# A change to a kernel

A Trainium2 kernel in Tile for eight cores. Each change is traced through the code before it is run; then its result is given, and at the end why.

## The inputs

From the reference program:

~~~python
D_MODEL = 1024
BATCH = 1
SEQ = 512
DEPTH = 1
N_MEM = 256
GDN_HEADS = 8
GDN_DK = 128
GDN_DV = 128
GDN_KW = GDN_HEADS * GDN_DK
GDN_VW = GDN_HEADS * GDN_DV
SHORT_CONV = 4
CHUNK = 64
CONV_CH = D_MODEL
CONV_WIDTH = 31
XATTN_HEADS = 4
XATTN_HD = D_MODEL // XATTN_HEADS
D_FF = 2816
QKV_W = 2 * GDN_KW + GDN_VW
IN_SIZES = (QKV_W, GDN_VW, GDN_HEADS, GDN_HEADS, 2 * CONV_CH, 2 * D_MODEL)
IN_WIDTH = QKV_W + GDN_VW + 2 * GDN_HEADS + 2 * CONV_CH + 2 * D_MODEL
DN_ALPHA = (2 * DEPTH) ** 0.25
DN_BETA = (8 * DEPTH) ** -0.25
LN_EPS = 1e-5
RMS_EPS = 1e-6
kernel_name = "hybrid_gdn_conformer_deepnorm_block"
_first_inputs = setup_float32
_narrow_inputs = setup_float32
~~~

The reference program's inputs, by name, type and shape, before any split over the cores:

~~~text
x: bfloat16 [1, 512, 1024]
mem: bfloat16 [1, 256, 1024]
ffn1_wg: bfloat16 [1, 1024, 2816]
ffn1_wu: bfloat16 [1, 1024, 2816]
ffn1_wd: bfloat16 [1, 2816, 1024]
ln1_g: bfloat16 [1, 1024]
ln1_b: bfloat16 [1, 1024]
w_in: bfloat16 [1, 1024, 8208]
gdn_conv_qkv: bfloat16 [1, 4, 3072]
gdn_a_log: bfloat16 [1, 8]
gdn_dt_bias: bfloat16 [1, 8]
gdn_norm_g: bfloat16 [1, 128]
w_gdn_out: bfloat16 [1, 1024, 1024]
conv_dw_w: bfloat16 [1, 31, 1024]
conv_dw_b: bfloat16 [1, 1024]
conv_ln_g: bfloat16 [1, 1024]
conv_ln_b: bfloat16 [1, 1024]
w_conv_out: bfloat16 [1, 1024, 1024]
b_conv_out: bfloat16 [1, 1024]
w_mix_out: bfloat16 [1, 1024, 1024]
ln2_g: bfloat16 [1, 1024]
ln2_b: bfloat16 [1, 1024]
w_xq: bfloat16 [1, 1024, 1024]
w_xkv: bfloat16 [1, 1024, 2048]
w_xo: bfloat16 [1, 1024, 1024]
ln3_g: bfloat16 [1, 1024]
ln3_b: bfloat16 [1, 1024]
ffn2_wg: bfloat16 [1, 1024, 2816]
ffn2_wu: bfloat16 [1, 1024, 2816]
ffn2_wd: bfloat16 [1, 2816, 1024]
ln4_g: bfloat16 [1, 1024]
ln4_b: bfloat16 [1, 1024]
~~~

## The kernel

This version passes the check below. Parts that the changes do not touch are left out, as marked.

~~~python
import concourse.bass as bass
from concourse import mybir
BF = mybir.dt.bfloat16
F32 = mybir.dt.float32
AF = mybir.ActivationFunctionType
ALU = mybir.AluOpType
AX = mybir.AxisListType
G8 = [list(range(8))]
ALPHA = 2.0 ** 0.25
A_HI = 1.1875
A_LO = ALPHA - A_HI
ALL = ("core_a", "core_b", "hbm")
H4 = ("core_a", "core_b")
SET_EL = "natural_log_exp_and_others"
SET_SI = "silu_and_others"
def input_shard_spec():
    return {
        "mem": (None, "hbm", None),
        "ffn1_wg": (None, None, ALL),
        "ffn1_wu": (None, None, ALL),
        "ffn1_wd": (None, ALL, None),
        "ffn2_wg": (None, None, ALL),
# ... lines 23 to 31 left out
def kernel(tc, ins, outs):
    nc = tc.nc
    out = outs[0]
    V, S, P, T = nc.vector, nc.scalar, nc.gpsimd, nc.tensor
    sp = nc.sync.partition_id()
    vp = nc.vector.partition_id()
    with tc.sbuf_pool(name="c", bufs=1) as cp, tc.sbuf_pool(name="s", bufs=1) as sb, \
            tc.psum_pool(name="p", bufs=1) as pp:
        def mm(o, l, r, st=True, en=True):
            T.matmul(o, l, r, start=st, stop=en, skip_group_check=True)
        def ps(name, w=512, tag="ps", bufs=6):
            return pp.tile([128, w], F32, name=name, tag=tag, bufs=bufs)
        def sbt(shape, dt, name, tag=None, bufs=1):
            return sb.tile(shape, dt, name=name, tag=tag or name, bufs=bufs)
        def after(load, ins_, why):
            tc.add_manual_dep(load.ins, ins_.ins.name,
                              mybir.DependencyInfo(mybir.DependencyClass.Sync, mybir.DependencyReason.DATA),
                              reason=why)
        gate = {"on": None, "hist": [], "depth": 0}
        def D(out, in_):
            i = nc.sync.dma_start(out=out, in_=in_)
            if gate["on"] is not None:
                after(i, gate["on"], "gate")
            if gate["depth"]:
                h = gate["hist"]
                if len(h) >= gate["depth"]:
                    after(i, h[-gate["depth"]], "depth")
                h.append(i)
            return i
        zw = cp.tile([128, 512], BF, name="zw")
        V.memset(zw[:], 0.0)
        ident = cp.tile([128, 128], BF, name="ident")
        P.memset(ident[:], 0.0)
        P.affine_select(out=ident[:], in_=ident[:], compare_op=ALU.not_equal, fill=1.0, base=0,
                        pattern=[[-1, 128]], channel_multiplier=1)
        wq_ = ps("warm", tag="acc", bufs=2)
        for _ in range(7):
# ... lines 69 to 78 left out
            def gu(h):
                D(out=wg[:, 2 * h:2 * h + 2, :], in_=gs[:, 2 * h:2 * h + 2, :])
                D(out=wu[:, 2 * h:2 * h + 2, :], in_=us[:, 2 * h:2 * h + 2, :])
            def dn():
                for j, n_ in ((0, 128), (1, 128), (2, 96)):
                    D(out=wd[:n_, j, :], in_=wds[128 * j:128 * j + n_, :])
# ... lines 85 to 90 left out
        rowsA = cp.tile([128, 128], BF, name="rowsA")
        rowsB = cp.tile([16, 128], BF, name="rowsB")
        V.memset(rowsA[:], 0.0)
        col = {}
        off = 0
        for n in ("ln1_g", "ln1_b", "conv_ln_g", "conv_ln_b", "b_conv_out", "ln2_g", "ln2_b",
                  "ln3_g", "ln3_b", "ln4_g", "ln4_b"):
            D(out=rowsA[off:off + 8, :], in_=ins[n][0].rearrange("(c p) -> c p", p=128))
            col[n] = off
            off += 8
        for n in ("conv_dw_b", "gdn_norm_g"):
            D(out=rowsA[off:off + 1, :], in_=ins[n][0:1, :])
            col[n] = off
            off += 1
        D(out=rowsA[off:off + 31, :], in_=ins["conv_dw_w"][0])
        col["dw"] = off
        off += 31
        for j in range(3):
            D(out=rowsB[4 * j:4 * j + 4, :], in_=ins["gdn_conv_qkv"][0][:, bass.ds(sp * 128 + 1024 * j, 128)])
        ad = cp.tile([1, 2], BF, name="ad")
        D(out=ad[:, 0:1], in_=ins["gdn_a_log"][:, :])
        D(out=ad[:, 1:2], in_=ins["gdn_dt_bias"][:, :])
        apre = sbt([128, 8192], BF, "apre", tag="D16")
        mem = apre[:, 0:1024]
        D(out=mem, in_=ins["mem"][0])
        aw = sbt([128, 4, 2048], BF, "aw", tag="B16")
        wxq = aw[:, 0, :].rearrange("p (k n) -> p k n", k=8)
        wxk = aw[:, 1, :].rearrange("p (k n) -> p k n", k=8)
        wxv = aw[:, 2, :].rearrange("p (k n) -> p k n", k=8)
# ... lines 120 to 124 left out
        for h in range(2):
            k4 = slice(4 * h, 4 * h + 4)
            D(out=wxk[:, k4, :], in_=kvs[:, k4, bass.ds(hoff, 256)])
        for h in range(2):
            k4 = slice(4 * h, 4 * h + 4)
            D(out=wxv[:, k4, :], in_=kvs[:, k4, bass.ds(hoff + 1024, 256)])
        for h in range(2):
            k4 = slice(4 * h, 4 * h + 4)
            D(out=wxq[:, k4, :], in_=xqs[:, k4, :])
        for h in range(2):
            D(out=wxo[:, h, :], in_=xos[:, h, :])
        wv = ins["w_in"][0].rearrange("(k p) n -> p k n", p=128)
        win = {}
        winall = sbt([128, 8, 8, 128], BF, "winall", tag="C16")
        wab = sbt([128, 8, 16], BF, "wab")
        woff = {"k": 1024, "q": 0, "v": 2048, "lin": 4112, "gate": 5136, "ga": 6160, "gc": 7184, "z": 3072}
        def load_win(n):
            win[n] = winall[:, len(win), :, :]
            for h in range(2):
                k4 = slice(4 * h, 4 * h + 4)
                D(out=win[n][:, k4, :], in_=wv[:, k4, bass.ds(sp * 128 + woff[n], 128)])
        load_win("k")
        D(out=wab[:], in_=wv[:, :, 4096:4112])
        load_win("q")
        load_win("v")
        def load_sq(n, tag):
            w = sbt([128, 8, 1024], BF, n, tag=tag)
            src = ins[n][0].rearrange("(k p) n -> p k n", p=128)
            for k in range(8):
                D(out=w[:, k, :], in_=src[:, k, :])
            return w
        ones = cp.tile([128, 128], BF, name="ones")
        V.memset(ones[:], 1.0)
        id2 = cp.tile([2, 2], F32, name="id2")
        V.tensor_copy(id2[:], ident[0:2, 0:2])
        identh = cp.tile([128, 128], BF, name="identh")
        V.tensor_scalar(out=identh[:], in0=ident[:], scalar1=0.5, scalar2=None, op0=ALU.mult)
        idah = cp.tile([128, 128], BF, name="idah")
        V.tensor_scalar(out=idah[:], in0=ident[:], scalar1=A_HI, scalar2=None, op0=ALU.mult)
        idal = cp.tile([128, 128], BF, name="idal")
        V.tensor_scalar(out=idal[:], in0=ident[:], scalar1=A_LO, scalar2=None, op0=ALU.mult)
        inv1024 = cp.tile([128, 128], BF, name="inv1024")
        V.memset(inv1024[:], 1.0 / 1024)
        inv128 = cp.tile([128, 128], BF, name="inv128")
        V.memset(inv128[:], 1.0 / 128)
        c128 = cp.tile([128, 128], BF, name="c128")
        V.memset(c128[:], 128.0)
        eps = cp.tile([128, 4], F32, name="eps")
# ... lines 173 to 176 left out
        def tri(name, dt, op, cm=1):
            t_ = cp.tile([128, 128], dt, name=name)
            P.memset(t_[:], 1.0)
            P.affine_select(out=t_[:], in_=t_[:], compare_op=op, fill=0.0, base=0,
                            pattern=[[-cm, 128]], channel_multiplier=cm)
            return t_
        xT = sbt([128, 8, 512], BF, "xT", tag="bigX")
        Fm = ((0, 128), (1, 128), (2, 96))
        def ffn_gu(n, w, rhs, pre=None):
            wg, wu, _ = w
            g = [ps(f"{n}g{j}") for j in range(3)]
            u = [ps(f"{n}u{j}") for j in range(3)]
            for k in range(8):
                if pre:
                    pre(k)
                for j, m in Fm:
                    mm(g[j][:m, :], wg[:, k, 128 * j:128 * j + m], rhs(k), k == 0, k == 7)
                    mm(u[j][:m, :], wu[:, k, 128 * j:128 * j + m], rhs(k), k == 0, k == 7)
            hT = sbt([128, 3, 512], BF, n + "hT", tag="hT")
            for j, m in Fm:
                sg = sbt([128, 512], BF, f"{n}sg{j}", tag="sg", bufs=2)
                S.activation(sg[:m, :], g[j][:m, :], AF.Silu)
                V.tensor_tensor(out=hT[:m, j, :], in0=sg[:m, :], in1=u[j][:m, :], op=ALU.mult)
            return hT
        def xpre(c):
            q = ps(f"xt{c}", tag="acc", bufs=2)
            for t in range(4):
                mm(q[:, 128 * t:128 * t + 128], xin[:, t, 128 * c:128 * c + 128], ident[:])
            V.tensor_copy(xT[:, c, 0:256], q[:, 0:256])
            S.copy(xT[:, c, 256:512], q[:, 256:512])
# ... lines 207 to 209 left out
        colA = cp.tile([128, 128], F32, name="colA")
        colB = cp.tile([128, 12], F32, name="colB")
        adc = cp.tile([128, 2], F32, name="adc")
        dg4 = cp.tile([128, 12, 128], BF, name="dg4")
        dg31 = cp.tile([128, 31, 128], BF, name="dg31")
        full = {}
        def params():
            q = ps("parq", tag="acc", bufs=2)
            mm(q[:, 0:128], rowsA[:], ident[:])
            mm(q[:, 128:140], rowsB[0:12, :], ident[0:12, 0:12])
            mm(q[:, 140:142], ones[0:1, :], ad[:])
            V.tensor_copy(colA[:], q[:, 0:128])
            V.tensor_copy(colB[:], q[:, 128:140])
            V.tensor_copy(adc[:], q[:, 140:142])
        def expand(n):
            t_ = cp.tile([128, 8, 64], BF, name="full_" + n)
            P.tensor_copy(t_[:], colA[:, col[n]:col[n] + 8].unsqueeze(2).to_broadcast([128, 8, 64]))
            full[n] = t_
        def ffn_out(n, w, hT, res, mid=None, post=None):
            wd = w[2]
            R = [sbt([128, 8, 128], BF, f"{n}R{j}", tag=f"R{j}") for j in range(4)]
            acc = ps(n + "acc", tag="acc", bufs=2)
            mm(acc[:], idah[:], res[:].rearrange("p c t -> p (c t)"), True, False)
            mm(acc[:], idal[:], res[:].rearrange("p c t -> p (c t)"), False, False)
            st = sbt([128, 8, 2, 64], BF, n + "xbs", tag="xbs")
            stp = ps(n + "stp", tag="acc", bufs=2)
            with tc.collective(replica_groups=G8, shared_outs=[r[:] for r in R], sems=4) as cc:
                for j in range(4):
                    pj = sbt([128, 8, 2, 64], BF, f"{n}P{j}", tag=f"P{j}")
                    for cj in range(2):
                        c = 2 * j + cj
                        o = ps(f"{n}o{c}")
                        for kk, m in Fm:
                            mm(o[:], wd[:m, kk, 128 * c:128 * c + 128], hT[:m, kk, :], kk == 0, kk == 2)
                        ov = o[:].rearrange("p (s t) -> p s t", s=8)
                        if cj:
                            V.tensor_copy(pj[:, :, cj, :], ov)
                        else:
                            S.copy(pj[:, :, cj, :], ov)
                    cc.remote_dma_broadcast_einops(R[j][:], pj[:].rearrange("p s c t -> p s (c t)"),
                                                   remote_sem=cc.sems[j], rearrange="R p S f -> S p R f")
                trig = cc.last_trigger
                if post:
                    post(trig)
                for j in range(4):
                    cc.wait_inc(cc.sems[j], 16, acquire=[R[j][:]])
                    for r in range(8):
                        mm(acc[:, 128 * j:128 * j + 128], identh[:], R[j][:, r, :], False, j == 3 and r == 7)
                    stats_piece(n, acc, st, stp, j)
            return acc, st, stp
        def stats_piece(n, acc, st, stp, j, w=2):
            a = acc[:, 64 * w * j:64 * w * (j + 1)].rearrange("p (c t) -> p c t", c=w)
            V.tensor_copy(st[:, w * j:w * j + w, 0, :], a)
            S.activation(st[:, w * j:w * j + w, 1, :], a, AF.Square)
            for c in range(w * j, w * j + w):
                mm(stp[:, 0:128], inv1024[:], st[:, c, :, :], c == 0, c == 7)
        def norm(n, x, stp, g, b, tag="x_b", halves=2, emit=None):
            mean = sbt([128, 64], F32, n + "mean", tag="mean")
            m2 = sbt([128, 64], F32, n + "m2", tag="m2")
            rs = sbt([128, 64], BF, n + "rs", tag="rs")
            V.tensor_copy(mean[:], stp[:, 0:64])
            S.activation(m2[:], stp[:, 0:64], AF.Square)
            V.tensor_tensor(out=m2[:], in0=stp[:, 64:128], in1=m2[:], op=ALU.subtract)
            V.tensor_scalar(out=m2[:], in0=m2[:], scalar1=0.0, scalar2=None, op0=ALU.max)
            S.activation(m2[:], m2[:], AF.Ln, bias=eps[:, 2:3])
            S.activation(rs[:], m2[:], AF.Exp, scale=-0.5)
            xc = sbt([128, 8, 64], BF, n + "xc", tag="xc")
            V.tensor_tensor(out=xc[:], in0=x, in1=mean[:].unsqueeze(1).to_broadcast([128, 8, 64]), op=ALU.subtract)
            V.tensor_tensor(out=xc[:], in0=xc[:], in1=full[g][:], op=ALU.mult)
            y = sbt([128, 8, 64], BF, n + "yb", tag=tag, bufs=2)
            w = 8 // halves
            for h in range(halves):
                c = slice(w * h, w * h + w)
                V.tensor_tensor(out=y[:, c, :], in0=xc[:, c, :], in1=rs[:].unsqueeze(1).to_broadcast([128, w, 64]),
                                op=ALU.mult)
                V.tensor_tensor(out=y[:, c, :], in0=y[:, c, :], in1=full[b][:, c, :], op=ALU.add)
                if emit:
                    emit(h, y)
            return y
        def norm_gather(n, acc, stp, g, b, tag):
            d = sbt([128, 2, 8, 256], BF, n + "all", tag=tag)
            with tc.collective(replica_groups=G8, shared_outs=[d[:, 0], d[:, 1]], sems=2) as cc:
                def emit(h, y):
                    cc.remote_dma_broadcast_einops(
                        d[:, h], y[:, 4 * h:4 * h + 4, :].rearrange("p c t -> p (c t)"),
                        remote_sem=cc.sems[h], repeat="R p f -> S p R f")
                y = norm(n, acc[:].rearrange("p (c t) -> p c t", c=8), stp, g, b, emit=emit)
                trig = cc.last_trigger
                for h in range(2):
                    cc.wait_inc(cc.sems[h], 16, acquire=[d[:, h]])
            dv = d[:].rearrange("p h r (k t) -> p h r k t", k=4)
            return y, (lambda k: dv[:, k // 4, :, k % 4, :]), trig
        Gl = sbt([128, 8, 128], BF, "Gl")
        VOl = sbt([128, 1024], BF, "VOl")
        def attn_pre():
            memT = apre[:, 1024:2048].rearrange("p (c t) -> p c t", c=8)
            for h in range(2):
                q = ps(f"memT{h}")
                for c in range(4):
                    mm(q[:, 128 * c:128 * c + 128], mem[:, 512 * h + 128 * c:512 * h + 128 * c + 128], ident[:])
                S.copy(memT[:, 4 * h:4 * h + 4, :], q[:].rearrange("p (c t) -> p c t", c=4))
            kv = apre[:, 2048:2560].rearrange("p (c t) -> p c t", c=4)
            q = ps("kvps")
            for i in range(4):
                w = wxk if i < 2 else wxv
                for k in range(8):
                    mm(q[:, 128 * i:128 * i + 128], w[:, k, 128 * (i % 2):128 * (i % 2) + 128], memT[:, k, :],
                       k == 0, k == 7)
            V.tensor_copy(kv, q[:].rearrange("p (c t) -> p c t", c=4))
            wqT = apre[:, 4096:6144].rearrange("p (d t) -> p d t", d=2)
            for d in range(2):
                for h in range(2):
                    q = ps(f"wqT{d}{h}")
                    for c in range(4):
                        mm(q[:, 128 * c:128 * c + 128], wxq[:, 4 * h + c, 128 * d:128 * d + 128], ident[:])
                    if h:
                        S.copy(wqT[:, d, 512 * h:512 * h + 512], q[:])
                    else:
                        V.tensor_copy(wqT[:, d, 512 * h:512 * h + 512], q[:])
            for h in range(2):
                q = ps(f"Gp{h}")
                for c in range(4):
                    for d in range(2):
                        mm(q[:, 128 * c:128 * c + 128], wqT[:, d, 512 * h + 128 * c:512 * h + 128 * c + 128],
                           kv[:, d, :], d == 0, d == 1)
                S.copy(Gl[:, 4 * h:4 * h + 4, :], q[:].rearrange("p (c t) -> p c t", c=4))
            for h in range(2):
                q = ps(f"VOp{h}")
                for d in range(2):
                    mm(q[:], kv[:, 2 + d, :], wxo[:, d, 512 * h:512 * h + 512], d == 0, d == 1)
                V.tensor_copy(VOl[:, 512 * h:512 * h + 512], q[:])
        def post1(trig):
            gate["on"] = trig
            load_win("gate")
            load_win("lin")
            S.preload_act_table_set(SET_EL)
        params()
        for n in ("ln1_g", "ln1_b"):
            expand(n)
        acc1, _, stp1 = ffn_out("ffn1", w1, h1, xres, post=post1)
        x1b, X1, trig1 = norm_gather("ln1", acc1, stp1, "ln1_g", "ln1_b", "bigX")
        attn_pre()
        tri32 = tri("tri32", F32, ALU.is_ge, cm=-1)
        for i in range(12):
            V.tensor_scalar(out=dg4[:, i, :], in0=ident[:], scalar1=colB[:, i:i + 1], scalar2=None, op0=ALU.mult)
        triu = tri("triu", BF, ALU.is_ge, cm=-1)
        strict = tri("strict", BF, ALU.is_gt, cm=1)
        lm = []
        prev = ident[:]
        for l in range(7):
            s2 = 2 << l
            if s2 == 128:
                b2 = ones[:]
            else:
                b_ = cp.tile([128, 128 // s2, s2], BF, name=f"blk{l}", tag=f"blk{l % 2}")
                P.memset(b_[:], 1.0)
                P.affine_select(out=b_[:], in_=b_[:], compare_op=ALU.is_ge, fill=0.0, base=0,
                                pattern=[[-s2, 128 // s2], [0, s2]], channel_multiplier=1)
                P.affine_select(out=b_[:], in_=b_[:], compare_op=ALU.is_ge, fill=0.0, base=s2 - 1,
                                pattern=[[s2, 128 // s2], [0, s2]], channel_multiplier=-1)
                b2 = b_[:].rearrange("p a b -> p (a b)")
            m_ = cp.tile([128, 128], BF, name=f"lm{l}")
            P.tensor_tensor(out=m_[:], in0=b2, in1=prev, op=ALU.subtract)
            P.tensor_tensor(out=m_[:], in0=m_[:], in1=strict[:], op=ALU.mult)
            lm.append(m_)
            prev = b2
        for i in range(31):
            P.tensor_scalar(out=dg31[:, i, :], in0=identh[:],
                            scalar1=colA[:, col["dw"] + i:col["dw"] + i + 1], scalar2=None, op0=ALU.mult)
        for n in ("conv_ln_g", "conv_ln_b", "b_conv_out", "ln2_g", "ln2_b", "ln3_g", "ln3_b", "ln4_g", "ln4_b"):
            expand(n)
# ... lines 381 to 388 left out
        Gall = sbt([128, 2, 8, 512], BF, "Gall", tag="G16")
        VOall = sbt([128, 2, 8, 512], BF, "VOall", tag="A16")
# ... lines 391 to 394 left out
        fill = {}
        def gather2(dst, src, s0):
            for h in range(2):
                cc.remote_dma_broadcast_einops(dst[:, h], src[:, 512 * h:512 * h + 512], remote_sem=cc.sems[s0 + h],
                                               repeat="R p f -> S p R f")
        def a2a(n):
            i = names.index(n)
            cc.remote_dma_broadcast_einops(rx[n][:], fill[n][:].rearrange("p (s t) -> p s t", s=8),
                                           remote_sem=cc.sems[i], rearrange="R p S f -> S p R f")
        def proj(n):
            q = ps("pj_" + n)
            for k in range(8):
                mm(q[:], win[n][:, k, :], X1(k), k == 0, k == 7)
            return q
# ... lines 409 to 413 left out
        sil = {}
        def conv4(n, j, func):
            q = ps("cv_" + n)
            for i in range(4):
                mm(q[:], dg4[:, 4 * j + i, :], pads[n][:, 1 + i:513 + i], i == 0, i == 3)
            sil[n] = sbt([128, 512], BF, "sil_" + n)
            S.activation(sil[n][:], q[:], func)
        q = proj("k")
        S.copy(pads["k"][:, 4:260], q[:, 0:256])
        V.tensor_copy(pads["k"][:, 260:516], q[:, 256:512])
# ... lines 424 to 437 left out
        S.copy(pads["q"][:, 4:260], q[:, 0:256])
        V.tensor_copy(pads["q"][:, 260:516], q[:, 256:512])
        conv4("q", 0, AF.Silu)
        S.preload_act_table_set(SET_EL)
        ab = sbt([128, 4, 2], F32, "ab")
        V.tensor_scalar(out=ab[:, :, 0:1], in0=abv[:, :, 0:1], scalar1=adc[:, 1:2], scalar2=None, op0=ALU.add)
        V.tensor_scalar(out=ab[:, :, 1:2], in0=abv[:, :, 1:2], scalar1=-1.0, scalar2=None, op0=ALU.mult)
        abn = sbt([128, 4, 2], F32, "abn")
        V.tensor_scalar(out=abn[:], in0=ab[:], scalar1=-1.0, scalar2=None, op0=ALU.mult)
        V.tensor_tensor(out=abn[:], in0=abn[:], in1=ab[:], op=ALU.max)
        S.activation(abn[:], abn[:], AF.Exp, scale=-1.0)
        S.activation(abn[:], abn[:], AF.Ln, bias=eps[:, 3:4])
        V.tensor_scalar(out=ab[:], in0=ab[:], scalar1=0.0, scalar2=None, op0=ALU.max)
        V.tensor_tensor(out=ab[:], in0=ab[:], in1=abn[:], op=ALU.add)
        ea = sbt([128, 1], F32, "ea")
        S.activation(ea[:], adc[:, 0:1], AF.Exp)
        gt = sbt([128, 4], F32, "gt")
        V.tensor_scalar(out=gt[:], in0=ab[:, :, 0], scalar1=ea[:], scalar2=-1.0, op0=ALU.mult, op1=ALU.mult)
        gbc = sbt([128, 4, 128], F32, "gbc", tag="P2")
        V.tensor_copy(gbc[:], gt[:].unsqueeze(2).to_broadcast([128, 4, 128]))
        beta = sbt([128, 4], F32, "beta")
        S.activation(beta[:], ab[:, :, 1], AF.Exp, scale=-1.0)
        gcp = ps("gcp")
        mm(gcp[:, 0:4], tri32[:], gt[:])
        gc = sbt([128, 4], F32, "gc")
        V.tensor_copy(gc[:], gcp[:, 0:4])
        GC = ps("GC", tag="acc", bufs=2)
# ... lines 465 to 468 left out
        for n in ("k", "q"):
            sq = sbt([128, 512], BF, "sq_" + n, tag="sq", bufs=2)
            V.tensor_tensor(out=sq[:], in0=sil[n][:], in1=sil[n][:], op=ALU.mult)
            q = ps("l2_" + n)
            mm(q[:], (ones if n == "k" else c128)[:], sq[:])
            rr = sbt([128, 512], F32, "rr_" + n, tag="R3")
            S.activation(rr[:], q[:], AF.Ln, bias=eps[:, 0:1] if n == "k" else eps[:, 1:2])
            rb = sbt([128, 512], BF, "rb_" + n, tag="rb", bufs=2)
            S.activation(rb[:], rr[:], AF.Exp, scale=-0.5)
            nrm[n] = sbt([128, 512], BF, "nrm_" + n)
            V.tensor_tensor(out=nrm[n][:], in0=sil[n][:], in1=rb[:], op=ALU.mult)
        kn, qn = nrm["k"], nrm["q"]
        dd = sbt([128, 4, 128], F32, "dd", tag="P0")
        V.tensor_tensor(out=dd[:], in0=GCv, in1=gc[:].unsqueeze(2).to_broadcast([128, 4, 128]), op=ALU.subtract)
        d1 = sbt([128, 4, 128], F32, "d1", tag="P1")
        V.scalar_tensor_tensor(out=d1[:], in0=dd[:], scalar=0.0,
                               in1=ab[:, :, 1:2].to_broadcast([128, 4, 128]), op0=ALU.max, op1=ALU.add)
        E1 = sbt([128, 4, 128], BF, "E1")
        S.activation(E1[:], d1[:], AF.Exp, scale=-1.0)
        KK = ps("KK")
        for t in range(4):
            c_ = slice(128 * t, 128 * t + 128)
            mm(KK[:, c_], kn[:, c_], kn[:, c_])
        M = sbt([128, 4, 128], BF, "M")
        V.tensor_tensor(out=M[:], in0=KK[:].rearrange("p (t c) -> p t c", t=4), in1=E1[:], op=ALU.mult)
        def mlevel(l):
            t_ = sbt([128, 4, 128], BF, f"M{l}", tag="Ml", bufs=5)
            e = V if l < 2 else P
            e.tensor_tensor(out=t_[:], in0=M[:], in1=lm[l][:].unsqueeze(1).to_broadcast([128, 4, 128]), op=ALU.mult)
            return t_
# ... lines 499 to 501 left out
        V.tensor_tensor(out=Tt[:], in0=idb, in1=Ml[0][:], op=ALU.subtract)
# ... lines 503 to 505 left out
        U = sbt([128, 4, 128], BF, "U0", tag="Uu", bufs=2)
        V.tensor_tensor(out=U[:], in0=idb, in1=q[:].rearrange("p (t c) -> p t c", t=4), op=ALU.subtract)
        for l in range(2, 7):
            Ml.append(mlevel(l))
        for l in range(1, 7):
            U2 = sbt([128, 4, 128], BF, f"U{l}", tag="Uu", bufs=2)
            T2 = sbt([128, 4, 128], BF, f"T{l}", tag="Tt", bufs=2) if l < 6 else None
            Y = sbt([128, 4, 128], BF, f"Ys{l}", tag="Ys", bufs=2)
# ... lines 514 to 548 left out
        d2 = sbt([128, 4, 128], F32, "d2", tag="P3")
        V.tensor_scalar(out=d2[:], in0=dd[:], scalar1=0.0, scalar2=None, op0=ALU.min)
        E2 = sbt([128, 4, 128], BF, "E2")
        S.activation(E2[:], d2[:], AF.Exp)
        egb = sbt([128, 512], BF, "egb", tag="egb")
        S.activation(egb[:], GC[:], AF.Exp)
        gl = sbt([128, 4], F32, "gl")
        V.tensor_copy(gl[:], GCv[:, :, 127])
        egl = sbt([128, 4], F32, "egl")
        S.activation(egl[:], gl[:], AF.Exp)
        edec = sbt([128, 4], F32, "edec")
        V.tensor_tensor(out=edec[:], in0=gl[:], in1=gc[:], op=ALU.subtract)
        S.activation(edec[:], edec[:], AF.Exp)
        bg = sbt([128, 4], F32, "bg")
        S.activation(bg[:], gc[:], AF.Exp)
        V.tensor_tensor(out=bg[:], in0=bg[:], in1=beta[:], op=ALU.mult)
        q = proj("v")
        V.tensor_copy(pads["v"][:, 4:516], q[:])
        conv4("v", 2, AF.Silu)
        P.tensor_tensor(out=E2[:], in0=E2[:], in1=triu[:].unsqueeze(1).to_broadcast([128, 4, 128]), op=ALU.mult)
        qg = sbt([128, 512], BF, "qg")
        V.tensor_tensor(out=qg[:], in0=qn[:], in1=egb[:], op=ALU.mult)
        KQ = ps("KQ")
# ... lines 572 to 575 left out
        V.tensor_tensor(out=aT[:], in0=KQ[:].rearrange("p (t c) -> p t c", t=4), in1=E2[:], op=ALU.mult)
# ... lines 577 to 583 left out
        V.tensor_tensor(out=vk[:, :, 1, :], in0=kv4, in1=bg[:].unsqueeze(2).to_broadcast([128, 4, 128]), op=ALU.mult)
        V.tensor_tensor(out=kdec[:], in0=kv4, in1=edec[:].unsqueeze(2).to_broadcast([128, 4, 128]), op=ALU.mult)
# ... lines 586 to 589 left out
        V.tensor_tensor(out=vk[:, :, 0, :], in0=vtok[:].rearrange("p (t d) -> p t d", t=4),
                        in1=beta[:].unsqueeze(2).to_broadcast([128, 4, 128]), op=ALU.mult)
        eglI = sbt([128, 4, 128], BF, "eglI")
        P.tensor_tensor(out=eglI[:], in0=idb, in1=egl[:].unsqueeze(2).to_broadcast([128, 4, 128]), op=ALU.mult)
# ... lines 594 to 605 left out
        AT = sbt([128, 4, 128], BF, "AT", tag="sil_q")
        V.tensor_tensor(out=AT[:, 0:3, :], in0=eglI[:, 0:3, :],
                        in1=qA[:, 0:384].rearrange("p (t c) -> p t c", t=3), op=ALU.subtract)
# ... lines 609 to 612 left out
        V.tensor_tensor(out=Qp[:], in0=qg[:].rearrange("p (t c) -> p t c", t=4),
                        in1=qQ[:].rearrange("p (t c) -> p t c", t=4), op=ALU.subtract)
# ... lines 615 to 629 left out
        def sig(n):
            q = proj(n)
            t_ = sbt([128, 512], BF, "sig_" + n)
            S.activation(t_[:], q[:], AF.Tanh, scale=0.5)
            return t_
        cpad = sbt([128, 544], BF, "cpad")
        V.memset(cpad[:, 0:32], 0.0)
        gt_ = sig("gate")
        q = proj("lin")
        V.scalar_tensor_tensor(out=cpad[:, 32:544], in0=gt_[:], scalar=1.0, in1=q[:], op0=ALU.add, op1=ALU.mult)
# ... lines 640 to 643 left out
        S.activation(fill["c"][:], q[:], AF.Identity, bias=colA[:, col["conv_dw_b"]:col["conv_dw_b"] + 1])
        a2a("c")
        trigc = cc.last_trigger
        gather2(Gall, Gl[:].rearrange("p k m -> p (k m)"), 4)
        fill["ga"] = sig("ga")
        V.tensor_scalar(out=fill["ga"][:], in0=fill["ga"][:], scalar1=0.5, scalar2=0.5, op0=ALU.mult, op1=ALU.add)
        a2a("ga")
        fill["gc"] = sig("gc")
        V.tensor_scalar(out=fill["gc"][:], in0=fill["gc"][:], scalar1=0.5, scalar2=0.5, op0=ALU.mult, op1=ALU.add)
        a2a("gc")
        wmx = load_sq("w_mix_out", "C16")
        q = proj("z")
        zz = sbt([128, 512], BF, "zz")
        S.activation(zz[:], q[:], AF.Silu)
        V.tensor_scalar(out=zz[:], in0=zz[:], scalar1=colA[:, col["gdn_norm_g"]:col["gdn_norm_g"] + 1],
                        scalar2=None, op0=ALU.mult)
        cc.wait_inc(cc.sems[0], 16, acquire=[rx["c"][:]])
# ... lines 661 to 664 left out
            mm(stpc[:, 0:64], inv1024[:], rx["c"][:, c, :], c == 0, c == 7)
        for c in range(8):
            mm(stpc[:, 64:128], inv1024[:], sq[:, c, :], c == 0, c == 7)
        S.preload_act_table_set(SET_EL)
        cy = norm("lnc", rx["c"][:], stpc, "conv_ln_g", "conv_ln_b", tag="cy", halves=1)
        cs = sbt([128, 8, 64], BF, "cs", tag="sil_k")
        S.activation(cs[:], cy[:], AF.Silu)
        def dense(o, w, a):
            for c in range(8):
                for k in range(8):
                    mm(o[:, 64 * c:64 * c + 64], w[:, k, 128 * c:128 * c + 128], a[:, k, :], False,
                       c == 7 and k == 7)
        yc = ps("yc", tag="acc", bufs=2)
        mm(yc[:], ident[:], full["b_conv_out"][:].rearrange("p c t -> p (c t)"), True, False)
        dense(yc, wco, cs)
        cc.wait_inc(cc.sems[2], 16, acquire=[rx["gc"][:]])
        ycb = sbt([128, 8, 64], F32, "ycb", tag="P0")
        V.tensor_tensor(out=ycb[:], in0=rx["gc"][:], in1=yc[:].rearrange("p (c t) -> p c t", c=8), op=ALU.mult)
        osq = sbt([128, 512], BF, "osq", tag="sq", bufs=2)
        S.activation(osq[:], oP[:], AF.Square)
        q = ps("rms")
        mm(q[:], inv128[:], osq[:])
        S.preload_act_table_set(SET_EL)
        rr = sbt([128, 512], F32, "rr_o", tag="R3")
        S.activation(rr[:], q[:], AF.Ln, bias=eps[:, 0:1])
        rb = sbt([128, 512], BF, "rb_o", tag="rb", bufs=2)
        S.activation(rb[:], rr[:], AF.Exp, scale=-0.5)
        og = sbt([128, 512], BF, "og", tag="M")
        V.tensor_tensor(out=og[:], in0=oP[:], in1=zz[:], op=ALU.mult)
        fill["o"] = sbt([128, 512], BF, "osend", tag="E1")
        V.tensor_tensor(out=fill["o"][:], in0=og[:], in1=rb[:], op=ALU.mult)
        a2a("o")
        trigo = cc.last_trigger
        gather2(VOall, VOl, 6)
        cc.wait_inc(cc.sems[1], 16, acquire=[rx["ga"][:]])
        cc.wait_inc(cc.sems[3], 16, acquire=[rx["o"][:]])
        ya = ps("ya", tag="acc", bufs=2)
# ... lines 702 to 704 left out
        V.tensor_tensor(out=yab[:], in0=rx["ga"][:], in1=ya[:].rearrange("p (c t) -> p c t", c=8), op=ALU.mult)
        ymb = sbt([128, 8, 64], BF, "ymb", tag="nrm_k")
        V.tensor_tensor(out=ymb[:], in0=yab[:], in1=ycb[:], op=ALU.add)
# ... lines 708 to 711 left out
        def stats(n, acc):
            st = sbt([128, 8, 2, 64], BF, n + "xbs", tag="xbs")
            stp = ps(n + "stp", tag="acc", bufs=2)
            for j in range(2):
                stats_piece(n, acc, st, stp, j, w=4)
            return stp
# ... lines 718 to 723 left out
        w2, gu2, dn2 = ffn_tiles("ffn2")
# ... lines 725 to 728 left out
        s_ps = ps("s_ps")
# ... lines 730 to 732 left out
        mx = sbt([128, 2], F32, "mx")
        V.reduce_max(mx[:], s_ps[:].rearrange("p (h m) -> p h m", h=2), AX.X)
        V.tensor_scalar(out=mx[:], in0=mx[:], scalar1=-1.0 / 16, scalar2=None, op0=ALU.mult)
        pe = sbt([128, 2, 256], BF, "pe", tag="R0")
        sm = sbt([128, 2], F32, "sm")
        pb = sbt([128, 2, 256], BF, "pb", tag="nrm_q")
        for h in range(2):
            S.activation(pe[:, h, :], s_ps[:, 256 * h:256 * h + 256], AF.Exp, bias=mx[:, h:h + 1], scale=1.0 / 16,
                         accum_out=sm[:, h:h + 1])
        V.reciprocal(sm[:], sm[:])
        for h in range(2):
# ... lines 744 to 759 left out
        stp3 = stats("ln3", xa)
        x3b, X3, _ = norm_gather("ln3", xa, stp3, "ln3_g", "ln3_b", "bigX")
        h2 = ffn_gu("ffn2", w2, X3)
        acc4, _, stp4 = ffn_out("ffn2", w2, h2, x3b, post=lambda t: S.preload_act_table_set(SET_EL))
        oall = sbt([64, 2, 8, 512], BF, "oall", tag="B16")
        otok = sbt([64, 1024], BF, "otok", tag="R1")
        ov = out[0].rearrange("(r t) f -> t r f", r=8)
        with tc.collective(replica_groups=G8, shared_outs=[oall[:, 0], oall[:, 1]], sems=2) as cc:
            def emit(h, y):
                q = ps(f"ot{h}")
                for c in range(4):
                    mm(q[0:64, 128 * c:128 * c + 128], y[:, 4 * h + c, :], ident[:])
                if h:
                    V.tensor_copy(otok[:, 512:1024], q[0:64, :])
                else:
                    S.copy(otok[:, 0:512], q[0:64, :])
                cc.remote_dma_broadcast_einops(oall[:, h], otok[:, 512 * h:512 * h + 512], remote_sem=cc.sems[h],
                                               repeat="R p f -> S p R f")
# ... lines 778 to 783 left out
~~~

## The check

Each version is built for the chip and then run in the instruction-level simulator with its race detector on. The run must end, and the outputs must be finite and agree with the reference within bounds. A version can fail by a data race, a semaphore race, a deadlock, NaN or inf, wrong values, a read of memory that it has not written, or a refusal by the build. The simulator fills memory that was never written with NaN and refuses most reads of bytes that still belong to an earlier tile. Tile gives a tile its slot at its first write; tiles of one tag take their slots in the order in which the code first writes them, while other ready work may be reordered; a deadlock over slots is found when the kernel is built.

## Change 1, to the kernel above

~~~diff
--- before.py
+++ after.py
@@ -47,6 +47,22 @@
             tc.add_manual_dep(load.ins, ins_.ins.name,
                               mybir.DependencyInfo(mybir.DependencyClass.Sync, mybir.DependencyReason.DATA),
                               reason=why)
+        sets = {"cur": None, "pre": None, "ins": []}
+        def nosync(a, b):
+            tc.add_manual_dep(a.ins, b.ins.name,
+                              mybir.DependencyInfo(mybir.DependencyClass.NoSync, mybir.DependencyReason.DATA),
+                              reason="activation tables")
+        def act(out, in_, func, **kw):
+            s_ = SET_EL if func in (AF.Exp, AF.Ln) else SET_SI
+            if s_ != sets["cur"]:
+                pre = S.preload_act_table_set(s_)
+                for i in sets["ins"]:
+                    nosync(pre, i)
+                sets.update(cur=s_, pre=pre, ins=[])
+            i = S.activation(out, in_, func, **kw)
+            nosync(i, sets["pre"])
+            sets["ins"].append(i)
+            return i
         gate = {"on": None, "hist": [], "depth": 0}
         def D(out, in_):
             i = nc.sync.dma_start(out=out, in_=in_)
@@ -93,26 +109,32 @@
         V.memset(rowsA[:], 0.0)
         col = {}
         off = 0
+        small = []
         for n in ("ln1_g", "ln1_b", "conv_ln_g", "conv_ln_b", "b_conv_out", "ln2_g", "ln2_b",
                   "ln3_g", "ln3_b", "ln4_g", "ln4_b"):
-            D(out=rowsA[off:off + 8, :], in_=ins[n][0].rearrange("(c p) -> c p", p=128))
+            small.append((rowsA[off:off + 8, :], ins[n][0].rearrange("(c p) -> c p", p=128)))
             col[n] = off
             off += 8
         for n in ("conv_dw_b", "gdn_norm_g"):
-            D(out=rowsA[off:off + 1, :], in_=ins[n][0:1, :])
+            small.append((rowsA[off:off + 1, :], ins[n][0:1, :]))
             col[n] = off
             off += 1
-        D(out=rowsA[off:off + 31, :], in_=ins["conv_dw_w"][0])
+        small.append((rowsA[off:off + 31, :], ins["conv_dw_w"][0]))
         col["dw"] = off
         off += 31
         for j in range(3):
-            D(out=rowsB[4 * j:4 * j + 4, :], in_=ins["gdn_conv_qkv"][0][:, bass.ds(sp * 128 + 1024 * j, 128)])
+            small.append((rowsB[4 * j:4 * j + 4, :], ins["gdn_conv_qkv"][0][:, bass.ds(sp * 128 + 1024 * j, 128)]))
         ad = cp.tile([1, 2], BF, name="ad")
-        D(out=ad[:, 0:1], in_=ins["gdn_a_log"][:, :])
-        D(out=ad[:, 1:2], in_=ins["gdn_dt_bias"][:, :])
+        small.append((ad[:, 0:1], ins["gdn_a_log"][:, :]))
+        small.append((ad[:, 1:2], ins["gdn_dt_bias"][:, :]))
+        def some(n):
+            for _ in range(min(n, len(small))):
+                D(*small.pop(0))
         apre = sbt([128, 8192], BF, "apre", tag="D16")
         mem = apre[:, 0:1024]
+        some(2)
         D(out=mem, in_=ins["mem"][0])
+        some(2)
         aw = sbt([128, 4, 2048], BF, "aw", tag="B16")
         wxq = aw[:, 0, :].rearrange("p (k n) -> p k n", k=8)
         wxk = aw[:, 1, :].rearrange("p (k n) -> p k n", k=8)
@@ -125,12 +147,15 @@
         for h in range(2):
             k4 = slice(4 * h, 4 * h + 4)
             D(out=wxk[:, k4, :], in_=kvs[:, k4, bass.ds(hoff, 256)])
+            some(3)
         for h in range(2):
             k4 = slice(4 * h, 4 * h + 4)
             D(out=wxv[:, k4, :], in_=kvs[:, k4, bass.ds(hoff + 1024, 256)])
+            some(2)
         for h in range(2):
             k4 = slice(4 * h, 4 * h + 4)
             D(out=wxq[:, k4, :], in_=xqs[:, k4, :])
+            some(2)
         for h in range(2):
             D(out=wxo[:, h, :], in_=xos[:, h, :])
         wv = ins["w_in"][0].rearrange("(k p) n -> p k n", p=128)
@@ -180,22 +205,52 @@
             P.affine_select(out=t_[:], in_=t_[:], compare_op=op, fill=0.0, base=0,
                             pattern=[[-cm, 128]], channel_multiplier=cm)
             return t_
+        tri32 = tri("tri32", F32, ALU.is_ge, cm=-1)
+        triu = tri("triu", BF, ALU.is_ge, cm=-1)
+        strict = tri("strict", BF, ALU.is_gt, cm=1)
+        lm = []
+        prev = ident[:]
+        for l in range(7):
+            s2 = 2 << l
+            if s2 == 128:
+                b2 = ones[:]
+            else:
+                b_ = cp.tile([128, 128 // s2, s2], BF, name=f"blk{l}", tag=f"blk{l % 2}")
+                P.memset(b_[:], 1.0)
+                P.affine_select(out=b_[:], in_=b_[:], compare_op=ALU.is_ge, fill=0.0, base=0,
+                                pattern=[[-s2, 128 // s2], [0, s2]], channel_multiplier=1)
+                P.affine_select(out=b_[:], in_=b_[:], compare_op=ALU.is_ge, fill=0.0, base=s2 - 1,
+                                pattern=[[s2, 128 // s2], [0, s2]], channel_multiplier=-1)
+                b2 = b_[:].rearrange("p a b -> p (a b)")
+            m_ = cp.tile([128, 128], BF, name=f"lm{l}")
+            P.tensor_tensor(out=m_[:], in0=b2, in1=prev, op=ALU.subtract)
+            P.tensor_tensor(out=m_[:], in0=m_[:], in1=strict[:], op=ALU.mult)
+            lm.append(m_)
+            prev = b2
         xT = sbt([128, 8, 512], BF, "xT", tag="bigX")
         Fm = ((0, 128), (1, 128), (2, 96))
         def ffn_gu(n, w, rhs, pre=None):
             wg, wu, _ = w
             g = [ps(f"{n}g{j}") for j in range(3)]
             u = [ps(f"{n}u{j}") for j in range(3)]
-            for k in range(8):
+            if pre:
+                pre(0)
+                pre(1)
+            for k in range(6):
                 if pre:
-                    pre(k)
+                    pre(k + 2)
                 for j, m in Fm:
-                    mm(g[j][:m, :], wg[:, k, 128 * j:128 * j + m], rhs(k), k == 0, k == 7)
-                    mm(u[j][:m, :], wu[:, k, 128 * j:128 * j + m], rhs(k), k == 0, k == 7)
+                    mm(g[j][:m, :], wg[:, k, 128 * j:128 * j + m], rhs(k), k == 0, False)
+                    mm(u[j][:m, :], wu[:, k, 128 * j:128 * j + m], rhs(k), k == 0, False)
+            for j, m in Fm:
+                for k in (6, 7):
+                    mm(g[j][:m, :], wg[:, k, 128 * j:128 * j + m], rhs(k), False, k == 7)
+                for k in (6, 7):
+                    mm(u[j][:m, :], wu[:, k, 128 * j:128 * j + m], rhs(k), False, k == 7)
             hT = sbt([128, 3, 512], BF, n + "hT", tag="hT")
             for j, m in Fm:
                 sg = sbt([128, 512], BF, f"{n}sg{j}", tag="sg", bufs=2)
-                S.activation(sg[:m, :], g[j][:m, :], AF.Silu)
+                act(sg[:m, :], g[j][:m, :], AF.Silu)
                 V.tensor_tensor(out=hT[:m, j, :], in0=sg[:m, :], in1=u[j][:m, :], op=ALU.mult)
             return hT
         def xpre(c):
@@ -223,7 +278,7 @@
             V.tensor_copy(adc[:], q[:, 140:142])
         def expand(n):
             t_ = cp.tile([128, 8, 64], BF, name="full_" + n)
-            P.tensor_copy(t_[:], colA[:, col[n]:col[n] + 8].unsqueeze(2).to_broadcast([128, 8, 64]))
+            V.tensor_copy(t_[:], colA[:, col[n]:col[n] + 8].unsqueeze(2).to_broadcast([128, 8, 64]))
             full[n] = t_
         def ffn_out(n, w, hT, res, mid=None, post=None):
             wd = w[2]
@@ -253,9 +308,13 @@
                     post(trig)
                 for j in range(4):
                     cc.wait_inc(cc.sems[j], 16, acquire=[R[j][:]])
-                    for r in range(8):
-                        mm(acc[:, 128 * j:128 * j + 128], identh[:], R[j][:, r, :], False, j == 3 and r == 7)
-                    stats_piece(n, acc, st, stp, j)
+                with tc.manual_schedule(engines={mybir.EngineType.PE}):
+                    for j in range(4):
+                        for r in range(8):
+                            mm(acc[:, 128 * j:128 * j + 128], identh[:], R[j][:, r, :], False, j == 3 and r == 7)
+                        if j:
+                            stats_piece(n, acc, st, stp, j - 1)
+                    stats_piece(n, acc, st, stp, 3)
             return acc, st, stp
         def stats_piece(n, acc, st, stp, j, w=2):
             a = acc[:, 64 * w * j:64 * w * (j + 1)].rearrange("p (c t) -> p c t", c=w)
@@ -271,8 +330,8 @@
             S.activation(m2[:], stp[:, 0:64], AF.Square)
             V.tensor_tensor(out=m2[:], in0=stp[:, 64:128], in1=m2[:], op=ALU.subtract)
             V.tensor_scalar(out=m2[:], in0=m2[:], scalar1=0.0, scalar2=None, op0=ALU.max)
-            S.activation(m2[:], m2[:], AF.Ln, bias=eps[:, 2:3])
-            S.activation(rs[:], m2[:], AF.Exp, scale=-0.5)
+            act(m2[:], m2[:], AF.Ln, bias=eps[:, 2:3])
+            act(rs[:], m2[:], AF.Exp, scale=-0.5)
             xc = sbt([128, 8, 64], BF, n + "xc", tag="xc")
             V.tensor_tensor(out=xc[:], in0=x, in1=mean[:].unsqueeze(1).to_broadcast([128, 8, 64]), op=ALU.subtract)
             V.tensor_tensor(out=xc[:], in0=xc[:], in1=full[g][:], op=ALU.mult)
@@ -342,39 +401,16 @@
             gate["on"] = trig
             load_win("gate")
             load_win("lin")
-            S.preload_act_table_set(SET_EL)
         params()
         for n in ("ln1_g", "ln1_b"):
             expand(n)
         acc1, _, stp1 = ffn_out("ffn1", w1, h1, xres, post=post1)
         x1b, X1, trig1 = norm_gather("ln1", acc1, stp1, "ln1_g", "ln1_b", "bigX")
         attn_pre()
-        tri32 = tri("tri32", F32, ALU.is_ge, cm=-1)
         for i in range(12):
             V.tensor_scalar(out=dg4[:, i, :], in0=ident[:], scalar1=colB[:, i:i + 1], scalar2=None, op0=ALU.mult)
-        triu = tri("triu", BF, ALU.is_ge, cm=-1)
-        strict = tri("strict", BF, ALU.is_gt, cm=1)
-        lm = []
-        prev = ident[:]
-        for l in range(7):
-            s2 = 2 << l
-            if s2 == 128:
-                b2 = ones[:]
-            else:
-                b_ = cp.tile([128, 128 // s2, s2], BF, name=f"blk{l}", tag=f"blk{l % 2}")
-                P.memset(b_[:], 1.0)
-                P.affine_select(out=b_[:], in_=b_[:], compare_op=ALU.is_ge, fill=0.0, base=0,
-                                pattern=[[-s2, 128 // s2], [0, s2]], channel_multiplier=1)
-                P.affine_select(out=b_[:], in_=b_[:], compare_op=ALU.is_ge, fill=0.0, base=s2 - 1,
-                                pattern=[[s2, 128 // s2], [0, s2]], channel_multiplier=-1)
-                b2 = b_[:].rearrange("p a b -> p (a b)")
-            m_ = cp.tile([128, 128], BF, name=f"lm{l}")
-            P.tensor_tensor(out=m_[:], in0=b2, in1=prev, op=ALU.subtract)
-            P.tensor_tensor(out=m_[:], in0=m_[:], in1=strict[:], op=ALU.mult)
-            lm.append(m_)
-            prev = b2
         for i in range(31):
-            P.tensor_scalar(out=dg31[:, i, :], in0=identh[:],
+            V.tensor_scalar(out=dg31[:, i, :], in0=identh[:],
                             scalar1=colA[:, col["dw"] + i:col["dw"] + i + 1], scalar2=None, op0=ALU.mult)
         for n in ("conv_ln_g", "conv_ln_b", "b_conv_out", "ln2_g", "ln2_b", "ln3_g", "ln3_b", "ln4_g", "ln4_b"):
             expand(n)
@@ -397,6 +433,8 @@
             for h in range(2):
                 cc.remote_dma_broadcast_einops(dst[:, h], src[:, 512 * h:512 * h + 512], remote_sem=cc.sems[s0 + h],
                                                repeat="R p f -> S p R f")
+        gather2(Gall, Gl[:].rearrange("p k m -> p (k m)"), 4)
+        gather2(VOall, VOl, 6)
         def a2a(n):
             i = names.index(n)
             cc.remote_dma_broadcast_einops(rx[n][:], fill[n][:].rearrange("p (s t) -> p s t", s=8),
@@ -417,7 +455,7 @@
             for i in range(4):
                 mm(q[:], dg4[:, 4 * j + i, :], pads[n][:, 1 + i:513 + i], i == 0, i == 3)
             sil[n] = sbt([128, 512], BF, "sil_" + n)
-            S.activation(sil[n][:], q[:], func)
+            act(sil[n][:], q[:], func)
         q = proj("k")
         S.copy(pads["k"][:, 4:260], q[:, 0:256])
         V.tensor_copy(pads["k"][:, 260:516], q[:, 256:512])
@@ -438,25 +476,24 @@
         S.copy(pads["q"][:, 4:260], q[:, 0:256])
         V.tensor_copy(pads["q"][:, 260:516], q[:, 256:512])
         conv4("q", 0, AF.Silu)
-        S.preload_act_table_set(SET_EL)
         ab = sbt([128, 4, 2], F32, "ab")
         V.tensor_scalar(out=ab[:, :, 0:1], in0=abv[:, :, 0:1], scalar1=adc[:, 1:2], scalar2=None, op0=ALU.add)
         V.tensor_scalar(out=ab[:, :, 1:2], in0=abv[:, :, 1:2], scalar1=-1.0, scalar2=None, op0=ALU.mult)
         abn = sbt([128, 4, 2], F32, "abn")
         V.tensor_scalar(out=abn[:], in0=ab[:], scalar1=-1.0, scalar2=None, op0=ALU.mult)
         V.tensor_tensor(out=abn[:], in0=abn[:], in1=ab[:], op=ALU.max)
-        S.activation(abn[:], abn[:], AF.Exp, scale=-1.0)
-        S.activation(abn[:], abn[:], AF.Ln, bias=eps[:, 3:4])
+        act(abn[:], abn[:], AF.Exp, scale=-1.0)
+        act(abn[:], abn[:], AF.Ln, bias=eps[:, 3:4])
         V.tensor_scalar(out=ab[:], in0=ab[:], scalar1=0.0, scalar2=None, op0=ALU.max)
         V.tensor_tensor(out=ab[:], in0=ab[:], in1=abn[:], op=ALU.add)
         ea = sbt([128, 1], F32, "ea")
-        S.activation(ea[:], adc[:, 0:1], AF.Exp)
+        act(ea[:], adc[:, 0:1], AF.Exp)
         gt = sbt([128, 4], F32, "gt")
         V.tensor_scalar(out=gt[:], in0=ab[:, :, 0], scalar1=ea[:], scalar2=-1.0, op0=ALU.mult, op1=ALU.mult)
         gbc = sbt([128, 4, 128], F32, "gbc", tag="P2")
         V.tensor_copy(gbc[:], gt[:].unsqueeze(2).to_broadcast([128, 4, 128]))
         beta = sbt([128, 4], F32, "beta")
-        S.activation(beta[:], ab[:, :, 1], AF.Exp, scale=-1.0)
+        act(beta[:], ab[:, :, 1], AF.Exp, scale=-1.0)
         gcp = ps("gcp")
         mm(gcp[:, 0:4], tri32[:], gt[:])
         gc = sbt([128, 4], F32, "gc")
@@ -472,9 +509,9 @@
             q = ps("l2_" + n)
             mm(q[:], (ones if n == "k" else c128)[:], sq[:])
             rr = sbt([128, 512], F32, "rr_" + n, tag="R3")
-            S.activation(rr[:], q[:], AF.Ln, bias=eps[:, 0:1] if n == "k" else eps[:, 1:2])
+            act(rr[:], q[:], AF.Ln, bias=eps[:, 0:1] if n == "k" else eps[:, 1:2])
             rb = sbt([128, 512], BF, "rb_" + n, tag="rb", bufs=2)
-            S.activation(rb[:], rr[:], AF.Exp, scale=-0.5)
+            act(rb[:], rr[:], AF.Exp, scale=-0.5)
             nrm[n] = sbt([128, 512], BF, "nrm_" + n)
             V.tensor_tensor(out=nrm[n][:], in0=sil[n][:], in1=rb[:], op=ALU.mult)
         kn, qn = nrm["k"], nrm["q"]
@@ -484,7 +521,7 @@
         V.scalar_tensor_tensor(out=d1[:], in0=dd[:], scalar=0.0,
                                in1=ab[:, :, 1:2].to_broadcast([128, 4, 128]), op0=ALU.max, op1=ALU.add)
         E1 = sbt([128, 4, 128], BF, "E1")
-        S.activation(E1[:], d1[:], AF.Exp, scale=-1.0)
+        act(E1[:], d1[:], AF.Exp, scale=-1.0)
         KK = ps("KK")
         for t in range(4):
             c_ = slice(128 * t, 128 * t + 128)
@@ -549,18 +586,18 @@
         d2 = sbt([128, 4, 128], F32, "d2", tag="P3")
         V.tensor_scalar(out=d2[:], in0=dd[:], scalar1=0.0, scalar2=None, op0=ALU.min)
         E2 = sbt([128, 4, 128], BF, "E2")
-        S.activation(E2[:], d2[:], AF.Exp)
+        act(E2[:], d2[:], AF.Exp)
         egb = sbt([128, 512], BF, "egb", tag="egb")
-        S.activation(egb[:], GC[:], AF.Exp)
+        act(egb[:], GC[:], AF.Exp)
         gl = sbt([128, 4], F32, "gl")
         V.tensor_copy(gl[:], GCv[:, :, 127])
         egl = sbt([128, 4], F32, "egl")
-        S.activation(egl[:], gl[:], AF.Exp)
+        act(egl[:], gl[:], AF.Exp)
         edec = sbt([128, 4], F32, "edec")
         V.tensor_tensor(out=edec[:], in0=gl[:], in1=gc[:], op=ALU.subtract)
-        S.activation(edec[:], edec[:], AF.Exp)
+        act(edec[:], edec[:], AF.Exp)
         bg = sbt([128, 4], F32, "bg")
-        S.activation(bg[:], gc[:], AF.Exp)
+        act(bg[:], gc[:], AF.Exp)
         V.tensor_tensor(out=bg[:], in0=bg[:], in1=beta[:], op=ALU.mult)
         q = proj("v")
         V.tensor_copy(pads["v"][:, 4:516], q[:])
@@ -630,7 +667,7 @@
         def sig(n):
             q = proj(n)
             t_ = sbt([128, 512], BF, "sig_" + n)
-            S.activation(t_[:], q[:], AF.Tanh, scale=0.5)
+            act(t_[:], q[:], AF.Tanh, scale=0.5)
             return t_
         cpad = sbt([128, 544], BF, "cpad")
         V.memset(cpad[:, 0:32], 0.0)
@@ -644,7 +681,6 @@
         S.activation(fill["c"][:], q[:], AF.Identity, bias=colA[:, col["conv_dw_b"]:col["conv_dw_b"] + 1])
         a2a("c")
         trigc = cc.last_trigger
-        gather2(Gall, Gl[:].rearrange("p k m -> p (k m)"), 4)
         fill["ga"] = sig("ga")
         V.tensor_scalar(out=fill["ga"][:], in0=fill["ga"][:], scalar1=0.5, scalar2=0.5, op0=ALU.mult, op1=ALU.add)
         a2a("ga")
@@ -654,7 +690,7 @@
         wmx = load_sq("w_mix_out", "C16")
         q = proj("z")
         zz = sbt([128, 512], BF, "zz")
-        S.activation(zz[:], q[:], AF.Silu)
+        act(zz[:], q[:], AF.Silu)
         V.tensor_scalar(out=zz[:], in0=zz[:], scalar1=colA[:, col["gdn_norm_g"]:col["gdn_norm_g"] + 1],
                         scalar2=None, op0=ALU.mult)
         cc.wait_inc(cc.sems[0], 16, acquire=[rx["c"][:]])
@@ -665,10 +701,9 @@
             mm(stpc[:, 0:64], inv1024[:], rx["c"][:, c, :], c == 0, c == 7)
         for c in range(8):
             mm(stpc[:, 64:128], inv1024[:], sq[:, c, :], c == 0, c == 7)
-        S.preload_act_table_set(SET_EL)
         cy = norm("lnc", rx["c"][:], stpc, "conv_ln_g", "conv_ln_b", tag="cy", halves=1)
         cs = sbt([128, 8, 64], BF, "cs", tag="sil_k")
-        S.activation(cs[:], cy[:], AF.Silu)
+        act(cs[:], cy[:], AF.Silu)
         def dense(o, w, a):
             for c in range(8):
                 for k in range(8):
@@ -684,18 +719,16 @@
         S.activation(osq[:], oP[:], AF.Square)
         q = ps("rms")
         mm(q[:], inv128[:], osq[:])
-        S.preload_act_table_set(SET_EL)
         rr = sbt([128, 512], F32, "rr_o", tag="R3")
-        S.activation(rr[:], q[:], AF.Ln, bias=eps[:, 0:1])
+        act(rr[:], q[:], AF.Ln, bias=eps[:, 0:1])
         rb = sbt([128, 512], BF, "rb_o", tag="rb", bufs=2)
-        S.activation(rb[:], rr[:], AF.Exp, scale=-0.5)
+        act(rb[:], rr[:], AF.Exp, scale=-0.5)
         og = sbt([128, 512], BF, "og", tag="M")
         V.tensor_tensor(out=og[:], in0=oP[:], in1=zz[:], op=ALU.mult)
         fill["o"] = sbt([128, 512], BF, "osend", tag="E1")
         V.tensor_tensor(out=fill["o"][:], in0=og[:], in1=rb[:], op=ALU.mult)
         a2a("o")
         trigo = cc.last_trigger
-        gather2(VOall, VOl, 6)
         cc.wait_inc(cc.sems[1], 16, acquire=[rx["ga"][:]])
         cc.wait_inc(cc.sems[3], 16, acquire=[rx["o"][:]])
         ya = ps("ya", tag="acc", bufs=2)
@@ -737,7 +770,7 @@
         sm = sbt([128, 2], F32, "sm")
         pb = sbt([128, 2, 256], BF, "pb", tag="nrm_q")
         for h in range(2):
-            S.activation(pe[:, h, :], s_ps[:, 256 * h:256 * h + 256], AF.Exp, bias=mx[:, h:h + 1], scale=1.0 / 16,
+            act(pe[:, h, :], s_ps[:, 256 * h:256 * h + 256], AF.Exp, bias=mx[:, h:h + 1], scale=1.0 / 16,
                          accum_out=sm[:, h:h + 1])
         V.reciprocal(sm[:], sm[:])
         for h in range(2):
@@ -760,7 +793,7 @@
         stp3 = stats("ln3", xa)
         x3b, X3, _ = norm_gather("ln3", xa, stp3, "ln3_g", "ln3_b", "bigX")
         h2 = ffn_gu("ffn2", w2, X3)
-        acc4, _, stp4 = ffn_out("ffn2", w2, h2, x3b, post=lambda t: S.preload_act_table_set(SET_EL))
+        acc4, _, stp4 = ffn_out("ffn2", w2, h2, x3b)
         oall = sbt([64, 2, 8, 512], BF, "oall", tag="B16")
         otok = sbt([64, 1024], BF, "otok", tag="R1")
         ov = out[0].rearrange("(r t) f -> t r f", r=8)
~~~

### Trace

1. Hunks in order.
 - `act`/`nosync`/`sets`: a wrapper that issues a table preload on a set change and adds NoSync edges.
 - `small`/`some`: the parameter loads into `rowsA`, `rowsB` and `ad` become a list, drained two or three at a time between the `mem`, `wxk`, `wxv` and `wxq` loads.
 - `tri32`, `triu`, `strict`, `lm` move up, before `xT`.
 - `ffn_gu`: `pre` runs two ahead; k = 6, 7 are regrouped by j. It touches PSUM tag `ps` (6 slots) and `acc` (2).
 - `expand` and `dg31` move from `P` to `V`.
 - `ffn_out`: four waits first, then a PE manual schedule with `stats_piece` one behind.
 - `post1` and the later places lose their `SET_EL` preloads; activations become `act`.
 - `gather2` for `Gall` (sems 4, 5) and `VOall` (sems 6, 7) moves to right after its definition.
 - `ffn2` loses `post`.

2. `act`. Does any edge point forwards? `nosync(pre, i)` makes a preload follow activations already issued, because `sets["ins"]` holds only earlier ones. `nosync(i, sets["pre"])` makes an activation follow a preload already issued. `after(load, ins_)` fixes the direction: the first argument depends on the second. Every edge runs backwards in code order, so these edges make no cycle. In the printed code `act` receives Silu, Tanh, Exp and Ln; Exp and Ln map to `SET_EL`, the others to `SET_SI`. Square and Identity stay on plain `S.activation`. The Trainium skill's ScalarE page says that cheap functions such as copy and identity appear in every set, and that the compiler back end places a load before every activation that needs one. Tables give no fault here.

3. `small`. Is the list drained? Appends, by loop:
 - the names `ln1_g, ln1_b, conv_ln_g, conv_ln_b, b_conv_out, ln2_g, ln2_b, ln3_g, ln3_b, ln4_g, ln4_b`: 11 entries;
 - `conv_dw_b, gdn_norm_g`: 2, total 13;
 - `conv_dw_w`: 1, total 14;
 - `rowsB` for j = 0, 1, 2: 3, total 17;
 - `ad[:, 0:1]` is entry 18, and `ad[:, 1:2]` is entry 19.

 Row offsets are unchanged: 88 + 2 + 31 = 121 rows of `rowsA`.

4. Drains. `some(n)` issues `min(n, len(small))` loads from the front.
 - `some(2)` before `mem`: 2 issued, 17 left.
 - `some(2)` after `mem`: 4 issued, 15 left.
 - `some(3)` stands at the indentation of `D(out=wxk...`, so inside `for h in range(2)`: h = 0 gives 7, h = 1 gives 10.
 - `some(2)` in the `wxv` loop: 12, then 14.
 - `some(2)` in the `wxq` loop: 16, then 18.

 After the last trip, 1 entry is left. The hunk header `-125,12 +147,15` admits exactly three added lines, and these are the three. No other added line in the diff calls `some`, and the left-out lines predate the name. The entry left over is `(ad[:, 1:2], ins["gdn_dt_bias"][:, :])`.

5. Who else writes `ad[:, 1:2]`? The tile is `ad = cp.tile([1, 2], BF, name="ad")`. No memset of it is printed, and before the change its column 1 was written by `D(out=ad[:, 1:2], in_=ins["gdn_dt_bias"][:, :])`, the line now turned into the stranded entry. So bytes 2 and 3 of partition 0 of `ad` have no writer in the printed code.

6. Who reads it? `params()` runs `mm(q[:, 140:142], ones[0:1, :], ad[:])`, with K = 1 and two moving columns. Column 1 of `ad` is read by TensorE on every core. The simulator holds NaN there, so `q[:, 141]` becomes NaN on all 128 partitions, then `V.tensor_copy(adc[:], q[:, 140:142])` carries it into `adc[:, 1:2]`. Next, `scalar1=adc[:, 1:2]` puts it in `ab[:, :, 0:1]`, then in `gt`, `gc` and the decay factors. The first event is the matmul's read of unwritten bytes; the NaN further on is its result. No ordering of ready work avoids it, since the load does not exist.

7. Masks moved up. `tri` needs nothing but `P` and `cp`; `lm` needs `ident`, `ones` and `strict`, all written above the new place. Tag `blk{l % 2}` has one slot: block l = 2 reuses the slot of l = 0, whose last reader is `m_` of l = 1, earlier in code. The block closes.

8. `ffn_gu`. `pre(0)`, `pre(1)`, then k = 0..5 calls `pre(2)` to `pre(7)`: all eight columns of `xT` are written before their use. Each of g[0..2], u[0..2] has its own bank, start at k == 0 and stop at k == 7; the tail passes start False. The sums take the same terms, k = 0..7.

9. `expand` and `dg31` on VectorE: `colA` is fp32 in SBUF, the outputs are bf16 in SBUF, and `scalar1` is a [128, 1] pointer, which the engine reads at its own dtype. These operands are legal.

10. `ffn_out`. The four waits each acquire their own `R[j]` at 16 on `cc.sems[j]`, ahead of all reads. In code order PE does acc pieces 0 and 1, then `stats_piece` 0, then piece 2, stats 1, piece 3, stats 2, stats 3. Are the VectorE and ScalarE reads of `acc` against PE writes to the same bank a collision? Tile serialises any same-bank pair of two engines within a tensor, and these edges follow code order, in which piece j is complete before its statistics are taken. The PE order agrees with it, so no cycle shows. `stp` still starts at c == 0 and ends at c == 7.

11. `gather2` early. `Gl` and `VOl` are fully written in `attn_pre()`, called above. Their semaphores 4 to 7 stay separate from 0 to 3. `trigc` and `trigo` are still taken directly after their own `a2a`. The waits for 4 to 7, the opening of the collective and the earlier holder of `A16` lie in left-out lines, so nothing is concluded from them. For `ffn2`, `post=None` is guarded by `if post`.

12. Weighing. One fault is certain on every schedule: 19 parameter loads are listed, 18 are issued, and `ad[:, 1:2]` is read by the `params()` matmul without ever having been written. It comes early, before any collective result matters. The forecast is a read of never-written memory; the second possibility is that the same fault is reported through the NaN that it spreads into `adc`.

Verdict before the run: it reads memory that it has not written, or goes out of bounds (chance of passing: 3 in 100).

### Result

The version read memory that it had not written, or went out of bounds.

~~~text
concourse.bass_interp.WorkerFailure: Worker process crashed during simulation: 1 (exit code 1), 2 (exit code 1), 3 (exit code 1), 4 (exit code 1), 5 (exit code 1), 6 (exit code 1), 7 (exit code 1), 8 (exit code 1)
Worker 1 raised RuntimeError: Attempt to read data for sbuf tensor ad_144 (id: 14) accessed memory that's partially uninitialized
(The other workers' errors are in this exception's `raised`, and on stderr.)
~~~

## Trying a fix

Steps 3 to 6 of the trace found this fault: the message's sbuf tensor `ad_144` is the [1, 2] tile `ad`, "partially uninitialized" because `small` holds 19 loads and the `some` calls issue 18, so the `gdn_dt_bias` load of `ad[:, 1:2]` is never made. A last drain must issue it.

~~~diff
--- before.py
+++ after.py
@@ -159,4 +159,5 @@
         for h in range(2):
             D(out=wxo[:, h, :], in_=xos[:, h, :])
+        some(len(small))
         wv = ins["w_in"][0].rearrange("(k p) n -> p k n", p=128)
         win = {}
~~~

The drain after the `wxo` loop issues the one load left, so all 19 run before `params()` reads `ad`; an empty list would issue nothing. The added line takes no memory. The risk is a second fault that the early stop hid: the early `gather2` into `Gall` and `VOall`, the latter's slot `A16` having a holder in left-out lines, or the PE manual schedule in `ffn_out`. These weigh more than the drain itself. Chance of passing: 66 in 100.

The patched version passed the check.

The run confirms that the nineteenth load was the missing one and that nothing else in change 1 fails the check; the patched version was not run on a chip. `some(len(small))` cures the fault: `ad[:, 1:2]` gets its real value, and no part of the change is given up. The same call after the `wxq` loop would also do. The early `gather2` calls and the PE manual schedule passed only together with the rest.

## Why change 1 failed

The deciding rule, that every byte a matmul such as this one reads must have been written, is the checker's; the count comes from the code. Before the change each parameter load was a direct `D` call where its tile was filled, so no load depended on a count of drains. By the code's dataflow the kernel would be at fault on a chip too (not run): `adc[:, 1:2]` would carry whatever those bytes held in place of `gdn_dt_bias` into `ab`, `gt` and the decay factors.

The trace in hindsight. The forecast was right, and steps 3 to 6 decided it. The spread of NaN into `adc` and beyond, which step 6 follows, did not take place in the run: the simulator refused the read of `ad` first. The result settles that no left-out line drains the list or writes that column before the read. Step 2 relied on the unprinted direction convention of the dependency call, inferred from `after`. Step 11 left the opening of the collective and the earlier holder of `A16` open because their lines are left out; the failing version was built but its simulation stopped at the read of `ad`, so it does not settle that question beyond the build; the patched version keeps those sends and passes.

To carry over. When direct loads are turned into a queue drained by fixed counts, multiply each drain by its loop trips and compare the sum with the number of entries, then look for the reader of whatever remains.
